# A change to a kernel

A Trainium2 kernel in Tile. Each change is traced through the code before it is run; then its result is given, and at the end why.

## The inputs

From the reference program:

~~~python
D_MODEL = 2048
BATCH = 1
SEQ = 256
DEPTH = 2
ATTN_HEADS = 8
QK_DIM = 64
V_DIM = 2 * QK_DIM
QK_WIDTH = ATTN_HEADS * 2 * QK_DIM
ATTN_WIDTH = ATTN_HEADS * V_DIM
Q_BLOCK = 128
ROPE_THETA = 10000.0
LRU_WIDTH = D_MODEL - ATTN_WIDTH
LRU_BLOCKS = 8
LRU_BLOCK = LRU_WIDTH // LRU_BLOCKS
LRU_CONV = 4
LRU_C = 8.0
D_FF = 3 * D_MODEL
FFN_CONV = 3
IN_WIDTH = 2 * QK_WIDTH + ATTN_WIDTH + 2 * LRU_WIDTH
EPS = 1e-6
kernel_name = "hymba_diffattn_rglru_convffn_trunk"
_drawn_inputs = setup_inputs
def setup_inputs(seed: int = 0) -> dict:
    key = jax.random.key(seed)
    ks = jax.random.split(key, 24)
    f32 = jnp.float32
    n = lambda k, shp, s: jax.random.normal(k, shp, f32) * s
    x = jax.random.normal(ks[0], (BATCH, SEQ, D_MODEL), f32)
    offs = jax.random.randint(ks[1], (BATCH, 1), 0, 1024, dtype=jnp.int32)
    positions = (offs + jnp.arange(SEQ, dtype=jnp.int32)[None, :]).astype(jnp.int32)
    u = jax.random.uniform(ks[2], (DEPTH, LRU_WIDTH), f32, minval=0.9, maxval=0.999)
    a0 = u ** (1.0 / LRU_C)
    lru_lambda = jnp.log(a0) - jnp.log1p(-a0)
    return {
        "x": x,
        "positions": positions,
        "attn_norm": 1.0 + n(ks[3], (DEPTH, D_MODEL), 0.02),
        "w_in": n(ks[4], (DEPTH, D_MODEL, IN_WIDTH), D_MODEL ** -0.5),
        "lambda_q1": n(ks[5], (DEPTH, QK_DIM), 0.1),
        "lambda_k1": n(ks[6], (DEPTH, QK_DIM), 0.1),
        "lambda_q2": n(ks[7], (DEPTH, QK_DIM), 0.1),
        "lambda_k2": n(ks[8], (DEPTH, QK_DIM), 0.1),
        "subln": 1.0 + n(ks[9], (DEPTH, V_DIM), 0.02),
        "lru_conv_w": n(ks[10], (DEPTH, LRU_CONV, LRU_WIDTH), LRU_CONV ** -0.5),
        "lru_conv_b": n(ks[11], (DEPTH, LRU_WIDTH), 0.01),
        "gate_a_w": n(ks[12], (DEPTH, LRU_BLOCKS, LRU_BLOCK, LRU_BLOCK), LRU_BLOCK ** -0.5),
        "gate_a_b": n(ks[13], (DEPTH, LRU_BLOCKS, LRU_BLOCK), 0.01),
        "gate_x_w": n(ks[14], (DEPTH, LRU_BLOCKS, LRU_BLOCK, LRU_BLOCK), LRU_BLOCK ** -0.5),
        "gate_x_b": n(ks[15], (DEPTH, LRU_BLOCKS, LRU_BLOCK), 0.01),
        "lru_lambda": lru_lambda,
        "lru_norm": 1.0 + n(ks[16], (DEPTH, LRU_WIDTH), 0.02),
        "w_out": n(ks[17], (DEPTH, D_MODEL, D_MODEL), D_MODEL ** -0.5),
        "mlp_norm": 1.0 + n(ks[18], (DEPTH, D_MODEL), 0.02),
        "w_up": n(ks[19], (DEPTH, D_MODEL, 2 * D_FF), D_MODEL ** -0.5),
        "ffn_conv_w": n(ks[20], (DEPTH, FFN_CONV, 2 * D_FF), FFN_CONV ** -0.5),
        "ffn_conv_b": n(ks[21], (DEPTH, 2 * D_FF), 0.01),
        "w_down": n(ks[22], (DEPTH, D_FF, D_MODEL), D_FF ** -0.5),
        "final_norm": 1.0 + n(ks[23], (D_MODEL,), 0.02),
    }
def setup_inputs(seed=0):
    import zlib
    import numpy as np
    out = dict(_drawn_inputs(seed))
    spreads = {}
    factors = {'subln': 4.165,
     'gate_a_b': 22.355,
     'gate_x_b': 8.0,
     'lru_norm': 3.698,
     'mlp_norm': 3.228,
     'ffn_conv_b': 5.909,
     'final_norm': 8.202}
    for name, (base, spread) in spreads.items():
        noise = np.random.default_rng([zlib.crc32(name.encode()), seed]).standard_normal(out[name].shape)
        drawn = base * np.exp(spread * noise) if base else spread * noise
        out[name] = __import__('jax').numpy.asarray(drawn.astype(out[name].dtype))
    for name, factor in factors.items():
        out[name] = (out[name] * factor).astype(out[name].dtype)
    return out
~~~

## The kernel

This version passes the check below. Parts that the changes do not touch are left out, as marked.

~~~python
import math
from contextlib import ExitStack
import concourse.bass as bass
import concourse.tile as tile
from concourse import mybir
from concourse._compat import with_exitstack
F32 = mybir.dt.float32
F32R = mybir.dt.float32r
I32 = mybir.dt.int32
AF = mybir.ActivationFunctionType
ALU = mybir.AluOpType
AX = mybir.AxisListType
P = 128
D_MODEL = 2048
SEQ = 256
DEPTH = 2
HEADS = 8
QK_DIM = 64
V_DIM = 128
LRU = 1024
LT = LRU // P
D_FF = 6144
EPS = 1e-6
KD = D_MODEL // P
NPAIR = KD // 2
NPH = D_FF // P // 2
UB = 16
U_IN = 40
U_OUT = 16
U_UP = 96
U_DN = 48
U_LAYER = U_IN + U_OUT + U_UP + U_DN
C_LCW, C_LCB, C_GB, C_LAM, C_LN, C_LRU = 0, 32, 40, 56, 64, 72
C_AN, C_MN, C_SUB, C_FCW, C_FCB, C_LAYER = 72, 88, 104, 105, 393, 489
C_FN = DEPTH * C_LAYER
C_ALL = C_FN + 16
K_ID, K_MASK, K_INVF, K_SIGN, K_ALL = 0, 128, 256, 257, 258
LAM_INIT = [0.8 - 0.6 * math.exp(-0.3 * l) for l in range(DEPTH)]
TWO_PI = 2.0 * math.pi
C1 = 6.28125
C2 = 8117.0 / 2 ** 22
C3 = TWO_PI - C1 - C2
MAGIC = 12582912.0
TURNS = 4096.0
SB = 8
RUN = 16
HI_SHARE = 0.65
FIRST = 4
FINE = 2
LEAD = 4
FULL = (0, 1)
HI_LEAD = 5
LO_LEAD = 4
RAW_BUFS = 3
HI_BUFS = 7
LO_BUFS = 6
@with_exitstack
def trunk_kernel(ctx: ExitStack, tc: tile.TileContext, w, x, gains, pos, cst, kc, lamv, gw, out):
    nc = tc.nc
    pe, act, dve, pool, sync = nc.tensor, nc.scalar, nc.vector, nc.gpsimd, nc.sync
    const = ctx.enter_context(tc.tile_pool(name="const", bufs=1))
    rawp = ctx.enter_context(tc.tile_pool(name="raw", bufs=RAW_BUFS))
    hip = ctx.enter_context(tc.tile_pool(name="hi", bufs=HI_BUFS))
    lop = ctx.enter_context(tc.tile_pool(name="lo", bufs=LO_BUFS))
    xhp = ctx.enter_context(tc.tile_pool(name="xh", bufs=KD))
    actp = ctx.enter_context(tc.tile_pool(name="actp", bufs=24))
    t2 = ctx.enter_context(tc.tile_pool(name="t2", bufs=8))
    t1 = ctx.enter_context(tc.tile_pool(name="t1", bufs=3))
    rp = ctx.enter_context(tc.tile_pool(name="rp", bufs=1))
    sm = ctx.enter_context(tc.tile_pool(name="sm", bufs=16))
    ps_main = ctx.enter_context(tc.tile_pool(name="ps_main", bufs=2, space=bass.MemoryType.PSUM))
    ps_sc = ctx.enter_context(tc.tile_pool(name="ps_sc", bufs=1, space=bass.MemoryType.PSUM))
    ps_t = ctx.enter_context(tc.tile_pool(name="ps_t", bufs=2, space=bass.MemoryType.PSUM))
    def tmp2(name):
        return t2.tile([P, 2, SEQ + 3], F32, tag="t2", name=name)[:, :, 0:SEQ]
    def tmp1(name, n=SEQ):
        return t1.tile([P, SEQ], F32, tag="t1", name=name)[:, 0:n]
    def small(name, n):
        return sm.tile([P, 16], F32, tag="sm", name=name)[:, 0:n]
    gain_sb = const.tile([P, 2 * KD], F32, name="gain_sb")
    cst_sb = const.tile([P, C_ALL], F32, name="cst_sb")
    kc_sb = const.tile([P, K_ALL], F32, name="kc_sb")
    lam_sb = t2.tile([P, 2, SEQ + 3], F32, tag="t2", name="lam_sb").rearrange("p a b -> p (a b)")[
        :, 0:DEPTH * 4 * QK_DIM
    ]
    pos_sb = t1.tile([P, SEQ], I32, tag="t1", name="pos_sb")
    x_sb = [const.tile([P, 2, SEQ], F32, name=f"x{i}") for i in range(NPAIR)]
    trig_sb = const.tile([P, 2, SEQ], F32, name="trig_sb")
    ones = const.tile([P, 1], F32, name="ones")
    mones = const.tile([P, 1], F32, name="mones")
    mhalf = const.tile([P, 2], F32, name="mhalf")
    half_sb = const.tile([P, 1], F32, name="half_sb")
    hb_sb = const.tile([P, DEPTH, 2 * LT], F32, name="hb_sb")
    sp2_sb = const.tile([P, DEPTH, LT], F32, name="sp2_sb")
    decay_sb = const.tile([P, DEPTH, LT], F32, name="decay_sb")
    gsub_sb = const.tile([P, DEPTH], F32, name="gsub_sb")
    nlam_sb = const.tile([P, DEPTH], F32, name="nlam_sb")
    ident = kc_sb[:, K_ID:K_ID + P]
    def ccol(l, c, n=1):
        at = l * C_LRU + c if c < C_LRU else (DEPTH - 1) * C_LRU + l * (C_LAYER - C_LRU) + c
        return cst_sb[:, at:at + n]
    raw_t, hi_t, lo_t = {}, {}, {}
    half_unit = UB * P // 2
    PROJECTED = [(0, i) for i in range(NPAIR) if i not in FULL]
    rest = [(1, i) for i in range(NPAIR) if i not in FULL]
    for n, i in enumerate(FULL):
        rest.insert(3 * n + 2, (None, i))
    PROJECTED += rest
    stream = []
    for l in range(DEPTH):
        b = l * U_LAYER
        if l == 0:
            for i in range(KD // 2):
                quarter, part = divmod(i, 2)
                cols = slice(part * half_unit, (part + 1) * half_unit)
                stream.append([(b + quarter, cols), (b + 16 + quarter, cols)])
            order = [4, 5, 20, *range(6, 16), 21, 22, 23]
        else:
            order = [*range(0, 8)]
            for quarter in range(4):
                order += [16 + quarter, 8 + 2 * quarter, 9 + 2 * quarter]
            order += [20, 21, 22, 23]
        order += [*range(24, U_IN)]
        for half, i in PROJECTED:
            order += [U_IN + 8 * h + i for h in ((0, 1) if half is None else (half,))]
        order += [*range(U_IN + U_OUT, U_LAYER)]
        stream += [[(b + i, slice(0, UB * P))] for i in order]
    n_units = len(stream)
    state = {"load": 0, "hi": 0, "lo": 0, "blk": 0, "at": 0, "seq": 0, "side": 0, "hold": False}
    def new_raw(v):
        raw_t[v] = rawp.tile([P, UB * P], F32, tag="raw", name=f"raw{v}")
        return raw_t[v]
    def load_to(u):
        while state["load"] <= min(u, n_units - 1):
            v = state["load"]
            raw, at = new_raw(v), 0
            for unit, cols in stream[v]:
                n = cols.stop - cols.start
                sync.dma_start(out=raw[:, at:at + n], in_=w[unit, :, cols])
                at += n
            state["load"] += 1
    n_split = n_units * UB // SB
    def raw_part(v):
        ru, part = divmod(v, UB // SB)
        return raw_t[ru][:, part * SB * P:(part + 1) * SB * P]
    def hi_to(u):
        while state["hi"] <= min(u, n_split - 1):
            v = state["hi"]
            hi_t[v] = hip.tile([P, SB * P], F32R, tag="hi", name=f"hi{v}")
            act.activation(out=hi_t[v], in_=raw_part(v), func=AF.Copy)
            state["hi"] += 1
    def lo_to(u):
        while state["lo"] <= min(u, n_split - 1):
            v = state["lo"]
            lo_t[v] = lop.tile([P, SB * P], F32R, tag="lo", name=f"lo{v}")
            dve.tensor_tensor(out=lo_t[v], in0=raw_part(v), in1=hi_t[v].bitcast(F32), op=ALU.subtract)
            if (v + 1) % (UB // SB) == 0:
                raw_t.pop(v // (UB // SB))
            state["lo"] += 1
    deferred = []
    def defer(n, fn):
        state["seq"] += 1
        deferred.append((state["blk"] + n, state["seq"], fn))
    def steps(*pairs):
        for n, fn in pairs:
            defer(n, fn)
    def run_due(everything=False):
        while True:
            due = [d for d in deferred if everything or d[0] <= state["blk"]]
            if not due:
                return
            d = min(due, key=lambda e: e[0])
            deferred.remove(d)
            d[2]()
    def passed(blocks):
        state["blk"] += blocks
    def next_blocks(n, timed=True):
        b = state["at"]
        u, s = divmod(b, SB)
        if s == 0:
            hi_t.pop(u - 1, None)
            lo_t.pop(u - 1, None)
            lo_to(u)
        if state["hold"]:
            pass
        elif s == 0:
            hi_to(u + HI_LEAD)
        elif s == SB // 2:
            lo_to(u + LO_LEAD)
            load_to(state["lo"] // (UB // SB) + RAW_BUFS - 1)
        state["at"] += n
        if timed:
            run_due()
            passed(n)
        return hi_t[u][:, s * P:(s + n) * P], lo_t[u][:, s * P:(s + n) * P]
    def narrow_group(dst, table, keys):
        last = len(keys) - 1
        for i, key in enumerate(keys):
            wh, wl = next_blocks(1)
            o = table[key]
            pe.matmul(out=dst, lhsT=wh, rhs=o[:, 0], start=(i == 0), stop=False)
            pe.matmul(out=dst, lhsT=wh, rhs=o[:, 1], start=False, stop=False)
            pe.matmul(out=dst, lhsT=wl, rhs=o[:, 0], start=False, stop=(i == last))
    def wide_items(bank, table, keys, first=True, last=True):
        end = len(keys) - 1
        return [(bank, table, key, first and i == 0, last and i == end) for i, key in enumerate(keys)]
    def runs(items):
        for i in range(0, len(items), RUN):
            run(items[i:i + RUN])
    def run(items):
# ... lines 211 to 213 left out
        for side in sides:
            for i, (dst, table, key, first, last) in enumerate(items):
# ... lines 216 to 222 left out
                pe.matmul(
                    out=dst, lhsT=taken[i][side], rhs=o, start=first and side == sides[0],
                    stop=last and side == sides[1], skip_group_check=True,
                )
                passed(HI_SHARE if side == 0 else 1.0 - HI_SHARE)
    def evacuate(pb, dst, wait=0):
        def second_halves():
            act.activation(out=dst, in_=pb[:, :, SEQ:], func=AF.Copy)
        def first_halves():
            dve.tensor_tensor(out=dst, in0=pb[:, :, 0:SEQ], in1=dst, op=ALU.add)
        steps((wait + 1, second_halves), (wait + 4, first_halves))
    def banks(name):
        return ps_main.tile([P, 2, 512], F32, tag="main", name=name)
    def tbank(name, n=512):
        return ps_t.tile([P, 512], F32, tag="t", name=name)[:, 0:n]
    xh = {}
    def split_high(pool_, tag, name, src, scale):
        t = pool_.tile([P, 2, SEQ], F32R, tag=tag, name=name)
        act.activation(out=t[:, 0], in_=src, func=AF.Copy, scale=scale)
        return t
    def split_low(t, src, scale):
        dve.scalar_tensor_tensor(
            out=t[:, 1], in0=src, scalar=scale, in1=t[:, 0].bitcast(F32), op0=ALU.mult, op1=ALU.subtract
        )
    class Sums:
        def __init__(self, name, width):
            self.name, self.width, self.n = name, width, 0
        def add(self, sq):
            if self.n == 0:
                self.acc = rp.tile([P, 2, SEQ], F32, tag="acc", name=f"acc_{self.name}", bufs=1)
                self.kept = sq
            elif self.n == 1:
                dve.tensor_tensor(out=self.acc, in0=self.kept, in1=sq, op=ALU.add)
                self.kept = None
            else:
                dve.tensor_tensor(out=self.acc, in0=self.acc, in1=sq, op=ALU.add)
            self.n += 1
        def fold(self):
            dve.tensor_tensor(out=self.acc[:, 0], in0=self.acc[:, 0], in1=self.acc[:, 1], op=ALU.add)
        def total(self):
            ps = tbank(f"ss_{self.name}", 2)
            for tb in range(2):
                pe.matmul(
                    out=ps[:, tb:tb + 1], lhsT=self.acc[:, 0, tb * P:(tb + 1) * P], rhs=ones, start=True, stop=True
                )
            self.column([ps[:, 0:1], ps[:, 1:2]])
        def column(self, sums):
            v = small(f"v_{self.name}", 2)
            for tb in range(2):
                dve.tensor_scalar(
                    out=v[:, tb:tb + 1], in0=sums[tb], scalar1=1.0 / self.width, scalar2=EPS, op0=ALU.mult, op1=ALU.add
                )
            self.col = rp.tile([P, 2], F32, tag=f"col_{self.name[0]}", name=f"col_{self.name}", bufs=2)
            pool.tensor_tensor(out=self.col, in0=v, in1=mhalf, op=ALU.pow)
        def spread(self):
            pb = tbank(f"rb_{self.name}", SEQ)
            for tb in range(2):
                pe.matmul(
                    out=pb[:, tb * P:(tb + 1) * P], lhsT=self.col[:, tb:tb + 1].to_broadcast([P, P]), rhs=ident,
                    start=True, stop=True,
                )
            return pb
        def to_row(self):
            pb = self.spread()
            self.row = rp.tile([P, SEQ], F32, tag=f"row_{self.name[0]}", name=f"row_{self.name}", bufs=1)
            act.activation(out=self.row, in_=pb, func=AF.Copy)
        def finish(self, start):
            steps((start, self.fold), (start + 8, self.total), (start + 17, self.to_row))
        def row2(self):
            return self.row.unsqueeze(1).to_broadcast([P, 2, SEQ])
    def setup_tables():
        n, f = tmp2("turns"), tmp2("rest")
        ang, many = tmp1("ang"), tmp1("many")
        def twice(t):
            return t.unsqueeze(1).to_broadcast([P, 2, SEQ])
        def angle():
            dve.tensor_copy(out=many, in_=pos_sb)
            dve.tensor_scalar(out=ang, in0=many, scalar1=kc_sb[:, K_INVF:K_INVF + 1], scalar2=None, op0=ALU.mult)
        def coarse():
            pool.tensor_scalar(
                out=many, in0=ang, scalar1=1.0 / (TWO_PI * TURNS), scalar2=MAGIC, op0=ALU.mult, op1=ALU.add
            )
            pool.tensor_scalar(out=many, in0=many, scalar1=1.0, scalar2=-MAGIC, op0=ALU.mult, op1=ALU.add)
        def less_coarse():
            for c in (C1, C2):
                dve.scalar_tensor_tensor(
                    out=ang, in0=many, scalar=-c * TURNS, in1=ang, op0=ALU.mult, op1=ALU.add
                )
        def turns():
            for i, quarter in enumerate((0.25, 0.0)):
                pool.tensor_scalar(
                    out=n[:, i], in0=ang, scalar1=1.0 / TWO_PI, scalar2=quarter, op0=ALU.mult, op1=ALU.add
                )
            for c in (MAGIC, -MAGIC):
                pool.tensor_scalar(out=n, in0=n, scalar1=1.0, scalar2=c, op0=ALU.mult, op1=ALU.add)
        def reduced():
            dve.scalar_tensor_tensor(out=f, in0=n, scalar=-C1, in1=twice(ang), op0=ALU.mult, op1=ALU.add)
            for count, c in ((n, C2), (n, C3), (twice(many), C3 * TURNS)):
                dve.scalar_tensor_tensor(out=f, in0=count, scalar=-c, in1=f, op0=ALU.mult, op1=ALU.add)
            pool.tensor_scalar(
                out=f[:, 0], in0=f[:, 0], scalar1=1.0, scalar2=0.25 * TWO_PI, op0=ALU.mult, op1=ALU.add
            )
        def mirrored(side):
            pool.tensor_scalar(out=n, in0=f, scalar1=-1.0, scalar2=side * math.pi, op0=ALU.mult, op1=ALU.add)
        def folded(side):
            dve.tensor_tensor(out=f, in0=f, in1=n, op=ALU.min if side > 0 else ALU.max)
        def sines():
            act.activation(out=trig_sb, in_=f, func=AF.Sin)
        def signed():
            dve.tensor_scalar(
                out=trig_sb[:, 1], in0=trig_sb[:, 1], scalar1=kc_sb[:, K_SIGN:K_SIGN + 1], scalar2=None, op0=ALU.mult
            )
        steps(
            (0, angle), (8, coarse), (24, less_coarse), (30, turns), (50, reduced), (64, lambda: mirrored(1)),
            (76, lambda: folded(1)), (84, lambda: mirrored(-1)), (96, lambda: folded(-1)), (104, sines), (120, signed),
        )
    def setup_decay():
        def both(c, n):
            return cst_sb[:, 0:DEPTH * C_LRU].rearrange("p (l c) -> p l c", l=DEPTH)[:, :, c:c + n]
        def vec(name):
            return small(name, DEPTH * LT).rearrange("p (l c) -> p l c", l=DEPTH)
        lam = both(C_LAM, LT)
        e, z, z2, q = (vec(name) for name in ("e", "z", "z2", "q"))
        def exps():
            act.activation(out=e, in_=lam, func=AF.Abs)
            act.activation(out=e, in_=e, func=AF.Exp, scale=-1.0)
        def argument():
            dve.tensor_scalar(out=z, in0=e, scalar1=2.0, scalar2=None, op0=ALU.add)
            dve.reciprocal(out=z, in_=z)
            dve.tensor_mul(out=z, in0=z, in1=e)
            dve.tensor_mul(out=z2, in0=z, in1=z)
            dve.tensor_scalar(out=q, in0=z2, scalar1=1.0 / 19.0, scalar2=None, op0=ALU.mult)
        def terms(a, b):
            for i in range(a, b, -1):
                dve.scalar_tensor_tensor(
                    out=q, in0=q, scalar=1.0 / (2 * i + 1), in1=z2, op0=ALU.add, op1=ALU.mult
                )
        def close():
            dve.scalar_tensor_tensor(out=q, in0=q, scalar=1.0, in1=z, op0=ALU.add, op1=ALU.mult)
            dve.tensor_scalar(out=e, in0=lam, scalar1=-2.0, scalar2=0.0, op0=ALU.mult, op1=ALU.max)
            dve.scalar_tensor_tensor(out=sp2_sb, in0=q, scalar=4.0, in1=e, op0=ALU.mult, op1=ALU.add)
            dve.tensor_scalar(out=decay_sb, in0=sp2_sb, scalar1=-2.0, scalar2=None, op0=ALU.mult)
            dve.tensor_scalar(out=hb_sb, in0=both(C_GB, 2 * LT), scalar1=0.5, scalar2=None, op0=ALU.mult)
        steps((0, exps), (6, argument), (12, lambda: terms(8, 4)), (16, lambda: terms(4, 0)), (20, close))
    def setup_lambda():
        s = small("s", 2 * DEPTH)
        pairs = lam_sb.rearrange("p (m t b) -> p m t b", t=2, b=QK_DIM)
        def dots():
            pr = tmp2("pr")[:, 0].rearrange("p (m b) -> p m b", b=QK_DIM)
            dve.tensor_tensor(out=pr, in0=pairs[:, :, 0], in1=pairs[:, :, 1], op=ALU.mult)
            dve.reduce_sum(out=s, in_=pr, axis=AX.X)
        def exps():
            act.activation(out=s, in_=s, func=AF.Exp)
        def close():
            for l in range(DEPTH):
                d = s[:, 2 * l:2 * l + 1]
                dve.tensor_tensor(out=d, in0=s[:, 2 * l + 1:2 * l + 2], in1=d, op=ALU.subtract)
                dve.tensor_scalar(
                    out=nlam_sb[:, l:l + 1], in0=d, scalar1=LAM_INIT[l], scalar2=None, op0=ALU.subtract
                )
                dve.tensor_scalar(
                    out=gsub_sb[:, l:l + 1], in0=ccol(l, C_SUB), scalar1=1.0 - LAM_INIT[l], scalar2=None,
                    op0=ALU.mult,
                )
        steps((0, dots), (8, exps), (16, close))
    mixed = {}
    pair = {}
    def lru_front(l, j):
        i = j % 2
        if i == 0:
            pair.clear()
            for name in ("gl", "th", "bx"):
                pair[name] = actp.tile([P, 2, SEQ], F32, tag="a", name=f"{name}{l}_{j}")
            pair["xc"] = tmp2(f"xc{l}_{j}")
        both = dict(pair)
        xc, gl = both["xc"][:, i], both["gl"][:, i]
        xg = t2.tile([P, 2, SEQ + 3], F32, tag="t2", name=f"xg{l}_{j}")
        xs, body = xg[:, 0], xg[:, :, 3:]
        cw = ccol(l, C_LCW + 4 * j, 4)
        pool.memset(xs[:, 0:3], 0.0)
        def scaled():
            dve.tensor_tensor(out=body, in0=body, in1=norms["n"].row2(), op=ALU.mult)
        def first_tap():
            act.activation(out=xc, in_=xs[:, 0:SEQ], func=AF.Identity, scale=cw[:, 0:1], bias=ccol(l, C_LCB + j))
            act.activation(out=gl, in_=body[:, 1], func=AF.Gelu_apprx_tanh)
        def taps():
            for t in range(1, 4):
                dve.scalar_tensor_tensor(
                    out=xc, in0=xs[:, t:t + SEQ], scalar=cw[:, t:t + 1], in1=xc, op0=ALU.mult, op1=ALU.add
                )
        def start(n=0):
            steps((n + 6, scaled), (n + 9, first_tap), (n + 13, taps))
            if i:
                lru_back(l, j - 1, both, n + (25 if l else 27))
        return body, start
    def lru_back(l, j0, both, n):
        gl, th, bx, xc = (both[name] for name in ("gl", "th", "bx", "xc"))
        y = bx
        tl = {}
        def gates():
            tl["gp"] = [tbank(f"gp{l}_{j0 + i}") for i in range(2)]
            for i in range(2):
                for g in range(2):
                    pe.matmul(
                        out=tl["gp"][i][:, g * SEQ:(g + 1) * SEQ], lhsT=gate_w[g * LT + j0 + i], rhs=xc[:, i],
                        start=True, stop=True,
                    )
            if j0 == LT - 2:
                gate_w.clear()
        def tanhs(i):
            j, gp, tr = j0 + i, tl["gp"][i], th[:, i]
            if i == 0:
                tl["ti"], tl["u"] = tmp2(f"ti{l}_{j0}"), tmp2(f"u{l}_{j0}")
            sp, rate = sp2_sb[:, l, j:j + 1], decay_sb[:, l, j:j + 1]
            act.activation(out=tr, in_=gp[:, 0:SEQ], func=AF.Tanh, scale=0.5, bias=hb_sb[:, l, j:j + 1])
            act.activation(
                out=tl["ti"][:, i], in_=gp[:, SEQ:], func=AF.Tanh, scale=0.5, bias=hb_sb[:, l, LT + j:LT + j + 1]
            )
            act.activation(out=tl["u"][:, i], in_=tr, func=AF.Exp, scale=rate, bias=rate)
            act.activation(out=tr, in_=tr, func=AF.Tanh, scale=sp, bias=sp)
        def guess():
            act.activation(out=tl["u"], in_=tl["u"], func=AF.Identity, scale=0.5, bias=half_sb)
        def gated():
            dve.scalar_tensor_tensor(out=bx, in0=tl["ti"], scalar=1.0, in1=xc, op0=ALU.add, op1=ALU.mult)
        def invert():
            t, u = tl["ti"], tl["u"]
            dve.scalar_tensor_tensor(out=t, in0=th, scalar=1.0, in1=u, op0=ALU.add, op1=ALU.mult)
            dve.scalar_tensor_tensor(out=u, in0=t, scalar=2.0, in1=u, op0=ALU.subtract, op1=ALU.mult)
        def root():
            tl["sq"] = tmp2(f"sq{l}_{j0}")
            act.activation(out=tl["sq"], in_=th, func=AF.Sqrt)
        def decay():
            act.activation(out=th, in_=tl["u"], func=AF.Identity, scale=-2.0, bias=mones)
        def force():
            sq = tl["sq"]
            dve.scalar_tensor_tensor(out=sq, in0=sq, scalar=-1.0, in1=tl["u"], op0=ALU.mult, op1=ALU.mult)
            dve.tensor_tensor(out=bx, in0=sq, in1=bx, op=ALU.mult)
        def scans():
            for i in range(2):
                dve.tensor_tensor_scan(
                    out=tl["sq"][:, i], data0=th[:, i], data1=bx[:, i], initial=0.0, op0=ALU.mult, op1=ALU.add
                )
        def gate():
            dve.tensor_tensor(out=y, in0=tl["sq"], in1=gl, op=ALU.mult)
            lru_y[j0] = y
        def square():
            act.activation(out=gl, in_=y, func=AF.Square)
        def summed():
            lru_sums[l].add(gl)
            if j0 == LT - 2:
                lru_sums[l].finish(18)
                for p in range(0, LT, 2):
                    lru_split(l, p, 44 + 20 * p)
        steps(
            (n, gates), (n + 4, lambda: tanhs(0)), (n + 8, lambda: tanhs(1)), (n + 11, guess), (n + 12, root),
            (n + 19, gated), (n + 20, invert), (n + 24, decay), (n + 26, force), (n + 31, scans), (n + 34, gate),
            (n + 40, square), (n + 46, summed),
        )
    lru_y = {}
    def lru_split(l, j0, start):
        parts = {}
        def scaled():
            y = lru_y[j0]
            dve.tensor_tensor(out=y, in0=y, in1=lru_sums[l].row2(), op=ALU.mult)
        def high():
            for i in range(2):
                parts[i] = split_high(actp, "a", f"ml{l}_{j0 + i}", lru_y[j0][:, i], ccol(l, C_LN + j0 + i))
        def low():
            y = lru_y.pop(j0)
            for i in range(2):
                split_low(parts[i], y[:, i], ccol(l, C_LN + j0 + i))
                mixed[HEADS + j0 + i] = parts[i]
        steps((start, scaled), (start + 3, high), (start + 7, low))
    lru_sums = {}
    SEG = ((0, P), (P, 3 * P))
    vals = {}
    def attention(l, h, tabs):
        qk = tmp2(f"qk{l}_{h}")
        rot = tmp2(f"rot{l}_{h}")
        cr, sr = (tabs[:, i].unsqueeze(1).to_broadcast([P, 2, SEQ]) for i in range(2))
        mx = small(f"mx{l}_{h}", 4).rearrange("p (q c) -> p q c", q=2)
        tot = small(f"tot{l}_{h}", 4).rearrange("p (q c) -> p q c", q=2)
        ss = small(f"oss{l}_{h}", 2)
        rs = small(f"ors{l}_{h}", 2)
        tl = {}
        quarters = [slice(qb * P, (qb + 1) * P) for qb in range(2)]
        def turns():
            dve.stream_shuffle(rot, qk, [(i + 16) % 32 for i in range(32)])
            dve.tensor_tensor(out=qk, in0=qk, in1=cr, op=ALU.mult)
        def rope():
            dve.tensor_tensor(out=rot, in0=rot, in1=sr, op=ALU.mult)
            dve.tensor_tensor(out=qk, in0=qk, in1=rot, op=ALU.add)
        def scores():
            s = tl["s"] = ps_sc.tile([P, 2, 512], F32, tag="sc", name=f"s{l}_{h}")
            for qb, (a, b) in enumerate(SEG):
                for c in range(2):
                    r = slice(c * QK_DIM, (c + 1) * QK_DIM)
                    pe.matmul(
                        out=s[:, c, a:b], lhsT=qk[r, 0, quarters[qb]], rhs=qk[r, 1, 0:(qb + 1) * P],
                        start=True, stop=True,
                    )
        def maxima():
            s = tl["s"]
            diag = s.rearrange("p c (b t) -> p c b t", b=2)[:, :, :, 0:P]
            mask = kc_sb[:, K_MASK:K_MASK + P].unsqueeze(1).unsqueeze(1).to_broadcast([P, 2, 2, P])
            dve.tensor_tensor(out=diag, in0=diag, in1=mask, op=ALU.add)
            for qb, (a, b) in enumerate(SEG):
                dve.reduce_max(out=mx[:, qb], in_=s[:, :, a:b], axis=AX.X)
            dve.tensor_scalar(out=mx, in0=mx, scalar1=-scale, scalar2=None, op0=ALU.mult)
        scale = QK_DIM ** -0.5
        def exps():
            s = tl["s"]
            tl["p"] = [
                actp.tile([P, 4 * P], F32, tag="a", name=f"pr{l}_{h}_{c}")[:, 0:3 * P] for c in range(2)
            ]
            for qb, (a, b) in enumerate(SEG):
                for c in range(2):
                    act.activation(
                        out=tl["p"][c][:, a:b], in_=s[:, c, a:b], func=AF.Exp, scale=scale, bias=mx[:, qb, c:c + 1],
                        accum_out=tot[:, qb, c:c + 1],
                    )
        def weights():
            dve.reciprocal(out=tot, in_=tot)
            dve.tensor_scalar(
                out=tot[:, :, 1], in0=tot[:, :, 1], scalar1=nlam_sb[:, l:l + 1], scalar2=None, op0=ALU.mult
            )
        def second():
            p1 = tl["p"][1]
            for qb, (a, b) in enumerate(SEG):
                act.activation(out=p1[:, a:b], in_=p1[:, a:b], func=AF.Copy, scale=tot[:, qb, 1:2])
        def difference():
            p0, p1 = tl["p"]
            for qb, (a, b) in enumerate(SEG):
                dve.scalar_tensor_tensor(
                    out=p0[:, a:b], in0=p0[:, a:b], scalar=tot[:, qb, 0:1], in1=p1[:, a:b],
                    op0=ALU.mult, op1=ALU.add,
                )
        def turn():
            tb = tl["tb"] = tbank(f"at{l}_{h}", 3 * P)
            for i in range(3):
                pe.transpose(out=tb[:, i * P:(i + 1) * P], in_=tl["p"][0][:, i * P:(i + 1) * P], identity=ident)
            tl.pop("p")
        def turned():
            tl["at"] = t2.tile([P, 4 * P + 6], F32, tag="t2", name=f"at_sb{l}_{h}")[:, 0:3 * P]
            act.activation(out=tl["at"], in_=tl["tb"], func=AF.Copy)
        def values():
            at, ob = tl["at"], tbank(f"ob{l}_{h}", 2 * P)
            g, c = divmod(h, 4)
            v = [vals[g, tb][:, c * P:(c + 1) * P] for tb in range(2)]
            pe.matmul(out=ob[:, 0:P], lhsT=at[:, 0:P], rhs=v[0], start=True, stop=True)
            pe.matmul(out=ob[:, P:], lhsT=at[:, P:2 * P], rhs=v[0], start=True, stop=False)
            pe.matmul(out=ob[:, P:], lhsT=at[:, 2 * P:], rhs=v[1], start=False, stop=True)
            tl["ob"] = ob
        def squares():
            o = tl["o"] = tmp1(f"o{l}_{h}")
            for qb, r in enumerate(quarters):
                act.activation(out=o[:, r], in_=tl["ob"][:, r], func=AF.Square, accum_out=ss[:, qb:qb + 1])
        def mean():
            dve.tensor_scalar(out=ss, in0=ss, scalar1=1.0 / V_DIM, scalar2=EPS, op0=ALU.mult, op1=ALU.add)
            pool.tensor_tensor(out=rs, in0=ss, in1=mhalf, op=ALU.pow)
        def normed():
            for qb, r in enumerate(quarters):
                act.activation(out=tl["o"][:, r], in_=tl["ob"][:, r], func=AF.Copy, scale=rs[:, qb:qb + 1])
        def back():
            tb = tl["tb"] = tbank(f"ot{l}_{h}", SEQ)
            for qb, r in enumerate(quarters):
                pe.transpose(out=tb[:, r], in_=tl["o"][:, r], identity=ident)
        def high():
            tl["m"] = split_high(actp, "a", f"ma{l}_{h}", tl["tb"], gsub_sb[:, l:l + 1])
        def low():
            split_low(tl["m"], tl["tb"], gsub_sb[:, l:l + 1])
            mixed[h] = tl["m"]
        def start():
            if h == HEADS - 1:
                a, b, c = 19, 51, 83
            elif h == 0:
                a, b, c = 22, 63, 98
            else:
                a, b, c = 22, 54, 98
            steps(
                (5, turns), (8, rope), (a, scores), (a + 3, maxima), (a + 10, exps), (a + 16, weights),
                (a + 19, second), (a + 22, difference), (b, turn), (b + 3, turned), (b + 12, values), (b + 15, squares),
                (b + 19, mean), (b + 24, normed), (c, back), (c + 3, high), (c + 7, low),
            )
        return qk, start
    hidden = {}
    def mlp_front(l, i):
        us = t2.tile([P, 2, SEQ + 3], F32, tag="t2", name=f"us{l}_{i}")
        pool.memset(us[:, :, 1:3], 0.0)
        body = us[:, :, 3:]
        def scaled(s=None, source=None):
            dst, row = (body, norms["m"].row2()) if s is None else (body[:, s], norms["m"].row)
            dve.tensor_tensor(out=dst, in0=dst if source is None else source, in1=row, op=ALU.mult)
        cc = tmp2(f"cc{l}_{i}")
        tiles = (i, 2 * NPH + i)
        t = actp.tile([P, 2, SEQ], F32R, tag="a", name=f"h{l}_{i}")
        def first_tap(s):
            act.activation(
                out=cc[:, s], in_=us[:, s, 1:SEQ + 1], func=AF.Identity, scale=ccol(l, C_FCW + 3 * tiles[s]),
                bias=ccol(l, C_FCB + tiles[s]),
            )
        def taps(s):
            for j in range(1, 3):
                dve.scalar_tensor_tensor(
                    out=cc[:, s], in0=us[:, s, j + 1:j + 1 + SEQ], scalar=ccol(l, C_FCW + 3 * tiles[s] + j),
                    in1=cc[:, s], op0=ALU.mult, op1=ALU.add,
                )
        def gelu():
            act.activation(out=cc[:, 0], in_=cc[:, 0], func=AF.Gelu_apprx_tanh)
        def close():
            dve.tensor_tensor(out=cc[:, 0], in0=cc[:, 0], in1=cc[:, 1], op=ALU.mult)
        def high():
            act.activation(out=t[:, 0], in_=cc[:, 0], func=AF.Copy)
        def low():
            dve.tensor_tensor(out=t[:, 1], in0=cc[:, 0], in1=t[:, 0].bitcast(F32), op=ALU.subtract)
            hidden[i] = t
        def start():
            steps(
                (5, scaled), (8, lambda: first_tap(0)), (8, lambda: first_tap(1)), (11, lambda: taps(0)),
                (12, lambda: taps(1)), (14, gelu), (18, close), (20, high), (23, low),
            )
        def by_halves(pair):
            one = pair(0)
            runs(wide_items(one, xh, features))
            steps(
                (1, lambda: act.activation(out=body[:, 0], in_=one[:, SEQ:], func=AF.Copy)),
                (3, lambda: dve.tensor_tensor(out=body[:, 0], in0=one[:, 0:SEQ], in1=body[:, 0], op=ALU.add)),
# ... lines 650 to 652 left out
            narrow_group(two, xh, features)
            steps(
                (0, lambda: scaled(1, two)), (1, lambda: first_tap(1)), (3, lambda: taps(1)), (6, close),
                (8, high), (10, low),
            )
        return body, start, by_halves
    def next_operand(k, gain, tag):
        xk = x_sb[k // 2][:, k % 2]
        xh[k] = split_high(xhp, "xh", f"xh{tag}_{k}", xk, gain)
        split_low(xh[k], xk, gain)
    def square_pair(i, sums):
        sq = tmp2(f"xq_{sums.name}_{i}")
        act.activation(out=sq, in_=x_sb[i], func=AF.Square)
        sums.add(sq)
    norms = {}
    features = range(KD)
    def wide_pair(name, made):
        pb = banks(name)
        runs([item for s in range(2) for item in wide_items(pb[:, s], xh, features)])
        evacuate(pb, made[0])
        made[1]()
    def value_step(pv, k, wh, wl):
        for tb in range(2):
            run_due()
            th_, tl_ = (xh[k][:, s, tb * P:(tb + 1) * P] for s in range(2))
            pe.matmul(out=pv[:, tb], lhsT=th_, rhs=wh, start=(k == 0), stop=False)
            pe.matmul(out=pv[:, tb], lhsT=th_, rhs=wl, start=False, stop=False)
            pe.matmul(out=pv[:, tb], lhsT=tl_, rhs=wh, start=False, stop=(k == KD - 1))
            passed(2)
    def value_banks(l, g):
        return ps_sc.tile([P, 2, 512], F32, tag="sc", name=f"pv{l}_{g}")
    def value_quarter(l, g, quarter, pv):
        for k in range(4 * quarter, 4 * quarter + 4):
            wh, wl = next_blocks(4, timed=False)
            value_step(pv, k, wh, wl)
        if quarter == 3:
            defer(4, lambda: values_out(l, g, pv))
    def values_out(l, g, pv):
        for tb in range(2):
            v = actp.tile([P, 512], F32, tag="a", name=f"v{l}_{g}_{tb}")
            act.activation(out=v, in_=pv[:, tb], func=AF.Copy, scale=norms["n"].col[:, tb:tb + 1])
            vals[g, tb] = v
    def first_stage():
        fronts = [lru_front(0, j) for j in range(2)]
        rb = [banks(f"rb0_{j}") for j in range(2)]
        pv = value_banks(0, 0)
        n = norms["n"]
        tiles = KD * 8 // SB
        state["hi"] = state["lo"] = 4 * FINE // 2
        def part(table, u, g, k):
            at = (k % 2) * 4 * P
            return table[2 * u + g][:, at:at + 4 * P]
        def prepare(k):
            u = k // 2
            next_operand(k, gain_sb[:, k:k + 1], "s")
            if u >= FINE:
                if k % 2:
                    hi_to(2 * u + 1)
                    lo_to(2 * u + 1)
                return
            for g in range(2):
                v = 2 * u + g
                if k % 2 == 0:
                    hi_t[v] = hip.tile([P, SB * P], F32R, tag="hi", name=f"hi{v}")
                    lo_t[v] = lop.tile([P, SB * P], F32R, tag="lo", name=f"lo{v}")
                at = (k % 2) * 4 * P
                raw = raw_part(v)[:, at:at + 4 * P]
                act.activation(out=part(hi_t, u, g, k), in_=raw, func=AF.Copy)
                dve.tensor_tensor(
                    out=part(lo_t, u, g, k), in0=raw, in1=part(hi_t, u, g, k).bitcast(F32), op=ALU.subtract
                )
        def recurrent(k, side):
            u = k // 2
            for s in range(4):
                run_due()
                dst = rb[s // 2][:, s % 2]
                if side == 0:
                    pe.matmul(
                        out=dst, lhsT=part(hi_t, u, 0, k)[:, s * P:(s + 1) * P], rhs=xh[k].rearrange("p a b -> p (a b)"),
                        start=(k == 0), stop=(k == KD - 1), skip_group_check=True,
                    )
                else:
                    pe.matmul(
                        out=dst[:, 0:SEQ], lhsT=part(lo_t, u, 0, k)[:, s * P:(s + 1) * P], rhs=xh[k][:, 0],
                        start=False, stop=False, skip_group_check=True,
                    )
                passed(HI_SHARE if side == 0 else 1.0 - HI_SHARE)
        def values(k):
            value_step(pv, k, part(hi_t, k // 2, 1, k), part(lo_t, k // 2, 1, k))
        for k in range(0, KD + LEAD, 2):
            if k < KD:
                prepare(k)
                prepare(k + 1)
                raw_t.pop(k // 2, None)
                square_pair(k // 2, n)
                load_to(k // 2 + RAW_BUFS)
                if k == KD - 2:
                    n.finish(32)
            if k >= LEAD:
                i = k - LEAD
                if i == 0:
                    for kk in (0, 1):
                        for side in range(2):
                            recurrent(kk, side)
                        values(kk)
                else:
                    for kk, side in ((i, 0), (i, 1), (i + 1, 1), (i + 1, 0)):
                        recurrent(kk, side)
                if i == KD - 2:
                    for j, (body, start) in enumerate(fronts):
                        evacuate(rb[j], body, 4 * j)
                        start(10 + 6 * j)
                if i:
                    for kk in (i, i + 1):
                        values(kk)
                for g in range(2):
                    hi_t.pop(i + g)
                    lo_t.pop(i + g)
                if i >= KD - 6:
                    hi_to(tiles + (i - KD + 6) + 1)
                    lo_to(tiles + (i - KD + 6))
        state["at"] = tiles * SB
        defer(4, lambda: values_out(0, 0, pv))
    gate_w = {}
    def load_gates(l):
        for i in range(4):
            t = actp.tile([P, 4, P], F32, tag="a", name=f"gw{l}_{i}")
            sync.dma_start(out=t, in_=gw[l][:, 4 * i:4 * i + 4])
            for b in range(4):
                gate_w[4 * i + b] = t[:, b]
    def later_inputs():
        load_gates(0)
        sync.dma_start(out=kc_sb[:, P:], in_=kc[:, P:])
        sync.dma_start(out=pos_sb, in_=pos[0].partition_broadcast(P))
        sync.dma_start(out=cst_sb[:, DEPTH * C_LRU:], in_=cst[:, DEPTH * C_LRU:])
        sync.dma_start(out=lam_sb, in_=lamv[0].partition_broadcast(P))
    def add_group(pb, k):
        xk = x_sb[k // 2][:, k % 2]
        for s in range(2):
            dve.tensor_tensor(out=xk, in0=pb[:, s * SEQ:(s + 1) * SEQ], in1=xk, op=ALU.add)
    def add_pair(pb, i):
        for s in range(2):
            dve.tensor_tensor(out=x_sb[i], in0=pb[:, :, s * SEQ:(s + 1) * SEQ], in1=x_sb[i], op=ALU.add)
    def final_gain(k):
        xk = x_sb[k // 2][:, k % 2]
        act.activation(out=xk, in_=xk, func=AF.Copy, scale=cst_sb[:, C_FN + k:C_FN + k + 1])
    def closing_norm(pb):
        n = norms["n"]
        ss = [tbank(f"ss_last_{tb}", 1) for tb in range(2)]
        sq = tmp2("sq_last")
        def add_square(s):
            act.activation(out=sq[:, s], in_=x_sb[-1][:, s], func=AF.Square)
        def add_sums(src, start=False, stop=False):
            for tb in range(2):
                pe.matmul(out=ss[tb], lhsT=src[:, tb * P:(tb + 1) * P], rhs=ones, start=start, stop=stop)
        add_square(0)
        final_gain(KD - 2)
        steps(
            (2, n.fold), (12, lambda: add_sums(n.acc[:, 0], start=True)), (14, lambda: add_sums(sq[:, 0])),
        )
        narrow_group(pb[:, 0:SEQ], hidden, range(NPH, 2 * NPH))
        dve.tensor_tensor(out=x_sb[-1][:, 1], in0=pb[:, 0:SEQ], in1=x_sb[-1][:, 1], op=ALU.add)
        add_square(1)
        add_sums(sq[:, 1], stop=True)
        final_gain(KD - 1)
        n.column(ss)
        rows = n.spread().unsqueeze(1).to_broadcast([P, 2, SEQ])
        for i in range(NPAIR):
            dve.tensor_tensor(out=x_sb[i], in0=x_sb[i], in1=rows, op=ALU.mult)
            (sync if i % 2 else nc.scalar).dma_start(out=out[:, 2 * i:2 * i + 2], in_=x_sb[i])
    def wake_clock():
        zeros = actp.tile([P, 2, SEQ], F32, tag="a", name="zeros")
        dve.memset(zeros, 0.0)
        woken = tbank("woken")
        for _ in range(2):
            pe.matmul(out=woken, lhsT=zeros[:, 0, 0:P], rhs=zeros, start=True, stop=True)
        seen = small("seen", 1)
        defer(8, lambda: dve.tensor_copy(out=seen, in_=woken[:, 0:1]))
    with tc.manual_schedule():
        nc.scalar.dma_start(out=gain_sb, in_=gains)
        for k in range(2 * FINE):
            u, part = divmod(k, 2)
            raw = new_raw(u) if part == 0 else raw_t[u]
            if k and part == 0:
                sync.dma_start(out=x_sb[u], in_=x[:, k:k + 2])
            for g in range(2):
                if k == 0:
                    sync.dma_start(out=x_sb[0][:, g], in_=x[:, g])
                unit, cols = stream[u][g]
                at = cols.start + part * 4 * P
                sync.dma_start(
                    out=raw[:, g * half_unit + part * 4 * P:g * half_unit + (part + 1) * 4 * P],
                    in_=w[unit, :, at:at + 4 * P],
                )
            del raw
        state["load"] = FINE
        sync.dma_start(out=cst_sb[:, 0:DEPTH * C_LRU], in_=cst[:, 0:DEPTH * C_LRU])
        for i in range(FINE, NPAIR):
            sync.dma_start(out=x_sb[i], in_=x[:, 2 * i:2 * i + 2])
            if i < RAW_BUFS:
                load_to(i)
        sync.dma_start(out=kc_sb[:, 0:P], in_=kc[:, 0:P])
        dve.memset(ones, 1.0)
        dve.memset(mones, -1.0)
        dve.memset(mhalf, -0.5)
        dve.memset(half_sb, 0.5)
        norms["n"] = Sums("n_first", D_MODEL)
        table = small("table", 1)
        act.activation(out=table, in_=ones, func=AF.Gelu_apprx_tanh)
        wake_clock()
        for l in range(DEPTH):
            last = l == DEPTH - 1
            lru_sums[l] = Sums(f"l{l}", LRU)
            norm = norms["n"]
            if l:
                load_gates(l)
            else:
                defer(24, later_inputs)
                defer(18, setup_decay)
                defer(64, setup_lambda)
                defer(150, setup_tables)
                first_stage()
            for j in range(0 if l else 2, LT):
                wide_pair(f"rb{l}_{j}", lru_front(l, j))
                if l and 3 <= j < LT - 1:
                    if j == 3:
                        pv = value_banks(l, 0)
                    value_quarter(l, 0, j - 3, pv)
                if l == 0 and j == 2:
                    pv = value_banks(l, 1)
                    value_quarter(l, 1, 0, pv)
            if l:
                pv = value_banks(l, 1)
            for quarter in range(1 - l, 4):
                value_quarter(l, 1, quarter, pv)
            tabs = rp.tile([P, 2, SEQ], F32, tag="tabs", name=f"tabs{l}", bufs=1)
            dve.tensor_tensor(out=tabs, in0=trig_sb, in1=norm.row2(), op=ALU.mult)
            for h in range(HEADS):
                wide_pair(f"qk{l}_{h}", attention(l, h, tabs))
            mn = norms["m"] = Sums(f"m{l}", D_MODEL)
            for n, (half, i) in enumerate(PROJECTED):
                if n == len(PROJECTED) - 1:
                    state["hold"] = True
                    for s in range(2):
                        k, pb = 2 * i + s, tbank(f"po{l}_{half}_{i}_{s}")
                        runs(wide_items(pb, mixed, range(HEADS)))
                        add_group(pb, k)
                        next_operand(k, ccol(l, C_MN + k), f"m{l}")
                    square_pair(i, mn)
                    state["hold"] = False
                    break
                pb = banks(f"po{l}_{half}_{i}")
                items = [[], []]
                for s in range(2):
                    if half != 1:
                        items[s] += [wide_items(pb[:, s], mixed, range(HEADS, HEADS + LT), last=half is not None)]
                    if half != 0:
                        items[s] += [wide_items(pb[:, s], mixed, range(HEADS), first=half is not None)]
                runs([item for parts in zip(*items) for part in parts for item in part])
                add_pair(pb, i)
                if half != 0:
                    for k in (2 * i, 2 * i + 1):
                        next_operand(k, ccol(l, C_MN + k), f"m{l}")
                    square_pair(i, mn)
            mixed.clear()
            mn.finish(13)
            for half in range(2):
                for i in range(half * NPH, (half + 1) * NPH):
                    made = mlp_front(l, i)
                    if i % NPH == NPH - 1:
                        made[2](lambda s: tbank(f"pu{l}_{i}_{s}"))
                    else:
                        wide_pair(f"pu{l}_{i}", made)
                if half:
                    norms["n"] = Sums("n_last" if last else f"n{l}", D_MODEL)
                keys = range(half * NPH, (half + 1) * NPH)
                def arrived(k):
                    if half and not last:
                        next_operand(k, ccol(l + 1, C_AN + k), f"n{l}")
                for i in range(NPAIR):
                    if i < NPAIR - 1:
                        pb = banks(f"pd{l}_{half}_{i}")
                        runs([item for s in range(2) for item in wide_items(pb[:, s], hidden, keys)])
                        add_pair(pb, i)
                        for k in (2 * i, 2 * i + 1):
                            arrived(k)
                    elif last and half:
                        pb = banks(f"pd{l}_{half}_{i}_0")[:, 0]
                        runs(wide_items(pb, hidden, keys))
                        add_group(pb, 2 * i)
                        break
                    else:
                        pb = [tbank(f"pd{l}_{half}_{i}_{s}") for s in range(2)]
                        both = [item for b in pb for item in wide_items(b, hidden, keys)]
                        runs(both[:2 * RUN])
                        defer(2, lambda k=2 * i, pb=pb: add_group(pb[0], k))
                        defer(4, lambda k=2 * i: arrived(k))
                        runs(both[2 * RUN:])
                        add_group(pb[1], 2 * i + 1)
                        arrived(2 * i + 1)
                    if half:
                        square_pair(i, norms["n"])
                        if last:
                            for k in (2 * i, 2 * i + 1):
                                final_gain(k)
                if not (last and half):
                    hidden.clear()
            if not last:
                norms["n"].finish(13)
        closing_norm(banks("pd_closing")[:, 0])
def _feature_order():
    rows = []
    for c in range(2):
        for quad in range(2):
            for half in range(2):
                rows += [c * QK_DIM + half * 32 + quad * 16 + i for i in range(16)]
    return rows
def _weight_stream(np, w_in, w_out, w_up, w_down):
    units = np.empty((DEPTH * U_LAYER, P, UB, P), np.float32)
    order = np.array(_feature_order())
    for l in range(DEPTH):
        b = l * U_LAYER
# ... lines 975 to 983 left out
        for h in range(HEADS):
            units[b + 24 + 2 * h] = wi[:, :, h][:, :, order].transpose(1, 0, 2)
            units[b + 25 + 2 * h] = wi[:, :, HEADS + h][:, :, order].transpose(1, 0, 2)
        b += U_IN
        for half, rows in enumerate((slice(1024, 2048), slice(0, 1024))):
# ... lines 989 to 1001 left out
def _columns(np, a):
    a = np.asarray(a)
    return np.ascontiguousarray(a.reshape(-1, P).T)
# ... lines 1005 to 1008 left out
):
# ... lines 1010 to 1054 left out
    args = [
        nc.dram_tensor(n, a.shape, mybir.dt.from_np(a.dtype), kind="ExternalInput").ap() for n, a in arrays.items()
    ]
    args.append(nc.dram_tensor("out_0", (P, KD, SEQ), F32, kind="ExternalOutput").ap())
# ... lines 1059 to 1064 left out
~~~

## The check

Each version is built for the chip and then run in the instruction-level simulator with its race detector on. The run must end, and the outputs must be finite and agree with the reference within bounds. A version can fail by a data race, a semaphore race, a deadlock, NaN or inf, wrong values, a read of memory that it has not written, or a refusal by the build. The simulator fills memory that was never written with NaN and refuses most reads of bytes that still belong to an earlier tile. Tile gives a tile its slot at its first write; tiles of one tag take their slots in the order in which the code first writes them, while other ready work may be reordered; a deadlock over slots is found when the kernel is built.

## Change 1, to the kernel above

~~~diff
--- before.py
+++ after.py
@@ -114,7 +114,7 @@
                 quarter, part = divmod(i, 2)
                 cols = slice(part * half_unit, (part + 1) * half_unit)
                 stream.append([(b + quarter, cols), (b + 16 + quarter, cols)])
-            order = [4, 5, 20, *range(6, 16), 21, 22, 23]
+            order = [*range(4, 16), 20, 21, 22, 23]
         else:
             order = [*range(0, 8)]
             for quarter in range(4):
@@ -878,12 +878,8 @@
                     if j == 3:
                         pv = value_banks(l, 0)
                     value_quarter(l, 0, j - 3, pv)
-                if l == 0 and j == 2:
-                    pv = value_banks(l, 1)
-                    value_quarter(l, 1, 0, pv)
-            if l:
-                pv = value_banks(l, 1)
-            for quarter in range(1 - l, 4):
+            pv = value_banks(l, 1)
+            for quarter in range(4):
                 value_quarter(l, 1, quarter, pv)
             tabs = rp.tile([P, 2, SEQ], F32, tag="tabs", name=f"tabs{l}", bufs=1)
             dve.tensor_tensor(out=tabs, in0=trig_sb, in1=norm.row2(), op=ALU.mult)
~~~

### Trace

1. The diff, hunk by hunk.
 - Hunk 1: the layer 0 unit order becomes 4..15, 20, 21, 22, 23. It affects only which weight unit each stream position loads (tags "raw", "hi", "lo").
 - Hunk 2: value quarter 0 of group 1 in layer 0 moves from after `j == 2` to after the j loop. `value_banks(l, 1)` (PSUM tag "sc") moves with it, and block times from j=3 onward shift. Layer 1 gets the same sequence as before.

2. Does the stream still match its consumers? The first stage takes units 0..3 and 16..19 as halves. Each `wide_pair` takes 32 blocks, two units, so j=2..7 takes 4..15. Each quarter takes 4 × 4 = 16 blocks, one unit: 20..23. The new order equals the new consumption. Closed.

3. Is "sc" still safe with one buffer? `values_out(0, 0, pv)` is deferred 4 blocks after the first stage and is traced during j=2. The next "sc" tile is now first written at block 320. The last quarter still defers `values_out` by 4, ahead of `scores` for head 0. Closed by `defer(4, lambda: values_out(l, g, pv))`.

4. Is `trig_sb` written before `tabs` reads it? The first stage passes 16 × 8 = 128 blocks, six pairs 192, four quarters 64, so `tabs` is traced at 384. `setup_tables` starts at 150 and `signed` follows 120 later, at 270. The total is unchanged. Closed.

5. What moves in the deferred schedule? Pair start times T_j, before: j=2 at 128, then 176, 208, 240, 272, 304. After: 128, 160, 192, 224, 256, 288. Work tied to j≥3 comes 16 blocks earlier, but `defer(150, setup_tables)` is anchored at block 0 and does not move. Both use tag "t2", with `bufs=8`.

6. "t2" lifetimes, from the offsets:
 - xg_j is first written by `pool.memset(xs[:, 0:3], 0.0)` at T_j and last read by `taps` at T_j+32+13.
 - xc of a pair is first written by `first_tap` of its even j at T_j+32+9, and last read by `gated`.
 - For odd j, B = T_j+32 and `lru_back` starts at B+27. ti and u are written at B+31, sq at B+39; xc ends at B+46, ti at B+47 (`invert`), u at B+53 (`force`), sq at B+61 (`gate`).
 - turns: first write 180, last read 246 (`folded(-1)`). rest: 200 to 254 (`sines`).

7. First trips after the change. Fronts 0 and 1 start from block 120, so their gates come at 120+16+27 = 163. At 180 the live tiles are xc01, ti01, u01, sq01, xg3, xc23 and turns: 7. All four pair-01 tiles are gone by 197. At 200: xg3, xc23, xg4, turns, rest: 5. Closed so far.

8. Middle trip: j=3 ends at B=192, so ti23 and u23 are written at 223, xg5 at 224, sq23 at 231. xc45 is first written at T_4+41 = 233. Which tiles are live then?
 - xc23 to 238, ti23 to 239, u23 to 245, sq23 to 253
 - xg4 to 237, xg5 to 269
 - turns to 246, rest to 254

 That is eight tiles, and xc45 is a ninth.

9. Check the count on the passing order. xc45 is then written at 249 and turns ended at 246. Live are xc23 (254), ti23 (255), u23 (261), sq23 (269), xg4 (253), xg5 and rest (254): seven, and xc45 makes exactly eight. So the passing version fills the pool exactly, and the moved quarter kept turns out of it.

10. Can any slot free up without xc45? The write is `act.activation(out=xc, ...)` of j=4 on ScalarE. On VectorE the next related item is `taps` of j=4 at 237, which reads and writes that xc. `gated` (238), `invert` (239), `force` (245), `folded(-1)` (246) and `gate` (253) are all behind it. The Trainium skill states that the ScalarE and VectorE queues are strict FIFO. xg4 itself ends only with that `taps`; rest ends with ScalarE's `sines`, behind `first_tap`; xg5 needs `taps` of j=5. All eight releases lie behind the stalled write, under `tc.manual_schedule()`.

11. Could rounding remove the overlap? Part of `run` is left out, so `run_due` may be called at coarser points. `run_due` picks by smallest due block, so 231 (sq23), 233 (xc45), 237 and 238 keep their order, with four blocks of margin before the first release. Fractional shares do not close that gap.

12. Remaining place: xc67 is written at 297, after turns and rest have ended; live with it are xg6, xg7, xc45, ti45, u45 and sq45, seven in all. No second excess there.

13. Forecast: the stream order, PSUM and table order hold, but tag "t2" needs nine slots at block 233 with eight available, and every release waits behind the blocked `first_tap`. A slot deadlock, expected to be found when the kernel is built, comes first.

Verdict before the run: it deadlocks (chance of passing: 5 in 100).

### Result

The version deadlocked.

~~~text
DeadlockException: Deadlock detected!
Tile xc0_4_888 (needed by I-1045, InstActivation from kernel.py::406) is waiting for a slot of tag 't2' of pool 't2' (bufs=8); all of that tag's slots are held by rest_737, sq0_2_1036, ti0_2_1000, turns_736, u0_2_1001, xc0_2_641, xg0_4_889, xg0_5_1007.
Tile raw20_1093 (needed by I-1094, InstDMACopy from kernel.py::139) is waiting for a slot of tag 'raw' of pool 'raw' (bufs=3); all of that tag's slots are held by raw17_918, raw18_972, raw19_1041.
If the tiles on a line above must be live at the same time, raise bufs= for their tag or give some of them another tag.
  line 1055, in kernel: with tile.TileContext(nc) as tc:
~~~

## Trying a fix

Steps 8 and 10 found this fault. xc0_4 is the ninth "t2" tile at block 233; the eight named holders, including turns and rest, fill bufs=8. The raw20 wait, with raw17 to raw19 held, follows from the stall. One of the two table tiles should leave that peak.

~~~diff
--- before.py
+++ after.py
@@ -871,5 +871,5 @@
                 defer(18, setup_decay)
                 defer(64, setup_lambda)
-                defer(150, setup_tables)
+                defer(190, setup_tables)
                 first_stage()
             for j in range(0 if l else 2, LT):
~~~

turns now lives over blocks 220 to 286 and rest over 240 to 294. At 233 only turns joins the seven recurrent tiles: exactly eight. Before xc0_6 makes seven at 297, both are gone. signed comes at 310, ahead of tabs at 384. SBUF use is unchanged. The full peak leaves no spare slot, and the 16-block shift of the last recurrent work into attention could expose another pool, though its counts appear to fit. Chance of passing: 87 in 100.

The patched version passed the check.

The run confirms that the later start removes the overlap: the build found slots and the simulator's outputs agreed, though the patched version was not run on a chip. The patch cures the fault and keeps all of the change. It gives up 40 blocks of the tables' lead over `tabs`, with no slot to spare at the peak. Layer 1 runs no `setup_tables`, so no second place shows. The run does not prove each block number. The try has one direction wrong: `j == 7` now ends at block 320 instead of 336 while attention still starts at 384, so the last recurrent work comes 16 blocks earlier and less of it falls into attention.

## Why change 1 failed

The rule comes from the check and the message: a tile takes its slot at its first write, and a write beyond `bufs` live tiles waits for a release; if every release is ordered behind that write, the build deadlocks. Before the change, value quarter 0 after `j == 2` put the later pairs 16 blocks further on, while the tables' start was counted from block 0, so `turns` had ended in time.

On a chip. The build stops while the instructions are being ordered, so no program exists and nothing reaches a chip.

The trace in hindsight. Steps 8 and 10 decided it, and step 9 holds on a recount: in the passing order `turns` ends three blocks before the write at 249.

Step 11 was likely reasoning, since part of `run` is left out, and step 10 took it that `tc.manual_schedule()` keeps the traced order; the deadlock bears both out. The trace did not name the `raw20` wait.

The stream, PSUM and table order of steps 2 to 4 could not be tested by the failing build. The patched version keeps both hunks and passes, which bears out steps 2 and 3. For step 4 it has a later `signed`, at 310 instead of 270, still before `tabs` at 384. Step 12's count of seven still holds at 297, where both table tiles have ended.

To carry over. When a change moves a block of matmul work among steps scheduled by block count, recompute the first write and last read of every tile of each shared tag, including chains anchored to a fixed block such as `defer(150, setup_tables)`. Compare the peak with `bufs`, and check whether each release sits behind the waiting write, either on the same queue or on another queue behind an instruction that needs that write, as `taps` does here. An anchored chain can be moved too, if its tiles fit every later peak and its result still comes before its reader.
